# A change to a kernel

A Trainium2 kernel in raw Bass. Each change is traced through the code before it is run; then its result is given, and at the end why.

## The inputs

From the reference program:

~~~python
D_MODEL = 1024
BATCH = 1
SEQ = 256
DEPTH = 2
N_A_LAYERS = DEPTH // 2
N_B_LAYERS = DEPTH - N_A_LAYERS
PLE_DIM = 256
SSM_DIM = D_MODEL
SSM_GROUP_DIM = 16
SSM_GROUPS = SSM_DIM // SSM_GROUP_DIM
SSM_STATE = 64
SSM_CHUNK = 128
N_HEADS = 8
HEAD_DIM = 64
Q_BLOCK = 128
REL_BUCKETS = 32
REL_MAX_EXACT = REL_BUCKETS // 2
REL_MAX_DIST = 128
D_FF = 2816
CONV_WIDTH = 3
NEG_INF = -1e30
EPS = 1e-6
A_HEADS = 8
A_KV_HEADS = 2
A_WIDTH = A_HEADS * HEAD_DIM
A_KV_WIDTH = A_KV_HEADS * HEAD_DIM
IDX_HEADS = 4
IDX_DIM = 64
IDX_SCALE = (IDX_HEADS * IDX_DIM) ** -0.5
TOPK_MAX = 256
POOL_WINDOWS = (2, 4, 8, 16)
POOL_GROUP = 128
POOL_WIDTH = POOL_GROUP * len(POOL_WINDOWS)
EVEN_MIX_WIDTH = A_WIDTH + POOL_WIDTH
EVEN_IN_COLS = A_WIDTH + 2 * A_KV_WIDTH + IDX_HEADS * IDX_DIM + IDX_DIM + IDX_HEADS + POOL_WIDTH
C_HEADS = 16
C_WIDTH = C_HEADS * HEAD_DIM
D_FF_2 = -(-8 * D_MODEL // (3 * 256)) * 256
N_EVEN = (DEPTH + 1) // 2
N_ODD = DEPTH // 2
def setup_inputs(seed=0):
    out = dict(first_inputs(seed))
    for name, value in second_inputs(seed + 1).items():
        if name != "x":
            out[name + "_2"] = value
    return out
def setup_inputs(seed=0):
    import zlib
    import numpy as np
    out = dict(_drawn_inputs(seed))
    spreads = {}
    factors = {'ssm_norm': 3.835,
     'ssm_lambda_re': 8.0,
     'lambda_q1': 3.418,
     'lambda_k1': 4.62,
     'lambda_q2': 2.94,
     'lambda_k2': 4.326,
     'ple_norm': 3.691,
     'ev_q_norm_g_2': 8.0,
     'ev_k_norm_g_2': 8.0}
    for name, (base, spread) in spreads.items():
        noise = np.random.default_rng([zlib.crc32(name.encode()), seed]).standard_normal(out[name].shape)
        drawn = base * np.exp(spread * noise) if base else spread * noise
        out[name] = __import__('jax').numpy.asarray(drawn.astype(out[name].dtype))
    for name, factor in factors.items():
        out[name] = (out[name] * factor).astype(out[name].dtype)
    return out
~~~

## The kernel

This version passes the check below. Parts that the changes do not touch are left out, as marked.

~~~python
import math
from contextlib import ExitStack
import numpy as np
import concourse.bass as bass
from concourse import mybir
P = 128
D = 1024
T = 256
KT = D // P
TT = T // P
FF = 2816
STEPS = FF // (2 * P)
GROUPS, GDIM, STATE = 64, 16, 64
PAIRS = GROUPS // 2
# ... lines 15 to 20 left out
ROUND = 1.5 * 2.0 ** 23
LAM_INIT = 0.8 - 0.6 * math.exp(-0.3)
TWO_PI = 6.2831850
RING = 6
SPLIT = 3
QUARTERS = 4
STAGES = [("w_in", 4), ("glu", 8), ("ffn0", 3 * STEPS), ("ple0", 5), ("kvq", 12), ("wo", 4),
          ("ffn1", 3 * STEPS), ("ple1", 5), ("evin", 7), ("evout", 4), ("ffn2", 3 * STEPS),
          ("qkv", 12), ("out", 4), ("ffn3", 3 * STEPS)]
START, BANK, N_SLOTS, _u = {}, {}, 0, 0
for _name, _n in STAGES:
    START[_name], BANK[_name] = N_SLOTS, _u
# ... lines 33 to 49 left out
class Count:
    def __init__(self, sem):
        self.sem, self.n, self.i, self.per = sem, 0, None, 0
    def value(self):
        return self.n if self.i is None else self.i * self.per + self.n
    def enter(self, i, per):
        self.i, self.per, self.base = i, per, self.n
    def leave(self, turns):
        assert self.n - self.base == self.per, (self.n - self.base, self.per)
        self.n, self.i = self.base + self.per * turns, None
class Counts:
    def __init__(self, eng, sems):
        self.eng, self.sems, self.c = eng, sems, {}
    def of(self, name):
        if name not in self.c:
            self.c[name] = Count(self.sems(name))
        return self.c[name]
    def up(self, ins, name):
        c = self.of(name)
        c.n += 1
        ins.then_inc(c.sem, 1)
    def up_and_wait(self, ins, name):
        self.up(ins, name)
        self.eng.wait_ge(self.of(name).sem, self.of(name).value())
    def tell(self, name):
        c = self.of(name)
        c.n += 1
        self.eng.sem_inc(c.sem, 1)
    def wait(self, name, k=1):
        c = self.of(name)
        c.n += k
        self.eng.wait_ge(c.sem, c.value())
    def enter(self, i, **per):
        for name, k in per.items():
            self.of(name).enter(i, k)
        self.looped = list(per)
    def leave(self, turns):
        for name in self.looped:
            self.of(name).leave(turns)
def program(nc, a, out):
# ... lines 90 to 92 left out
    with ctx:
        def sb(name, shape, dt=f32):
            return ctx.enter_context(nc.sbuf_tensor(name, shape, dt))
        ring = sb("ring", [P, RING, 2048])
        with nc.sbuf_tensor("s5_work", [P, 2, SPLIT, 2048], f32) as s5_work:
# ... lines 98 to 106 left out
        with nc.sbuf_tensor("mix_r", [P, MIX], f32r) as mix_r:
            pass
        mix = sb("mix", [P, MIX])
        with nc.sbuf_tensor("s5_cm", [P, 2, 2, PAIRS, 32], f32) as s5_cm:
# ... lines 111 to 113 left out
        up = [ctx.enter_context(nc.psum_tensor(f"up{i}", [P, 2, T], f32)) for i in range(2)]
# ... lines 115 to 124 left out
        def sem(name):
            if name not in sems:
                sems[name] = ctx.enter_context(nc.semaphore(name))
            return sems[name]
        ring_full = [sem(f"ring_full{i}") for i in range(RING)]
        DMAS = ["par", "x", "s5_par", "s5_mat", "s5_c", "s5_t", "pe0", "pe1", "bias_oh", "bias_w",
                "bias_r", "halves", "causal", "stickmask", "outd"]
        dma = {n: sem(f"dma_{n}") for n in DMAS}
# ... lines 133 to 136 left out
                v = mix[:, at:at + n]
                if len(shape) == 2:
                    v = v.rearrange("p (a b) -> p a b", a=shape[0])
                if len(shape) == 3:
                    v = v.rearrange("p (a b c) -> p a b c", a=shape[0], b=shape[1])
                views.append(v)
                at += n
            assert at <= MIX, at
            return views
        (s_cs, s_sn, s_in, s_k0, s_y, s_tmat, s_prep, s_small, s_r) = carve(
            (PAIRS, P), (PAIRS, P), (2, 2, KT * P), (KT, P), (2, T), (P,), (3, PAIRS), (20, PAIRS), (4, P))
        def batches(v):
            return v.rearrange("p (n k a t) -> p n k a t", n=2, k=2, t=P)
        s_z, s_m = batches(s5_work[:, 0, 2]), batches(s5_work[:, 1, 2])
# ... lines 151 to 160 stand in the diff
            return v.rearrange("p (m i q) -> p m i q", m=4, i=2)
        (f_u, f_c, f_gg, f_h, f_pe) = carve((4, 258), (4, T), (2, T), (2, T), (4, T))
        gate_ps, val_ps, h_ps = side[:, 0, 0:T], side[:, 1, 0:T], side[:, 1, T:2 * T]
        (d_k, d_q, d_v, d_bias, d_tmp, d_sq, d_l, d_a, d_at, d_st, d_half) = carve(
            (KT, T), (KT, T), (TT, D), (HEADS, T), (3, 2 * T), (2, 2 * T), (2, 2 * T), (2, T),
            (2, 2 * T), (64,), (P,))
        at = KT * T * 2 + TT * D + HEADS * T + 12 * T + 8 * T + 64 + P
        d_sq_r = mix_r[:, at:at + 4 * T].rearrange("p (a b) -> p a b", a=2)
        d_half_r = mix_r[:, at + 4 * T:at + 4 * T + P]
        assert at + 4 * T + P <= MIX
        d_row = d_a.rearrange("p a b -> p (a b)")[0:HEADS, 0:384]
        d_oh = mix[0:33, 0:384 + HEADS]
        (e_v, e_k, e_q, e_pl, e_tmp, e_sq, e_l, e_a, e_at, e_mask, e_causal, e_w, e_rel, e_st, e_m8,
         e_out, e_cnt, e_pw, e_half, e_u, e_pa) = carve(
# ... lines 175 to 184 left out
        def by_parity(v):
            return v.rearrange("p (j s) -> p s j", s=2)
        def hi(name):
            return opnd[SET[name]][:, 0]
        def lo(name):
            return opnd[SET[name]][:, 1]
        block = ctx.enter_context(nc.Block())
        @block.sync
        def _(sp):
            def load(r, slot):
                sp.dma_start(ring[:, r], a["stream"][slot].rearrange("a p n -> (a p) n")).then_inc(ring_full[r], 16)
            sp.dma_start(par[:], a["par"]).then_inc(dma["par"], 16)
            sp.dma_start(x[:], a["x"]).then_inc(dma["x"], 16)
            for s in range(RING - 1):
                load(s, slice(s, s + 1))
            sp.wait_ge(sem("k0_ps"), 1)
            load(RING - 1, slice(RING - 1, RING))
            turns = N_SLOTS // RING - 1
            with sp.Fori(0, turns) as i:
                for r in range(RING):
                    sp.wait_ge(sem("w_ready"), i * RING + (r + 1))
                    load(r, bass.ds(i * RING + (RING + r), 1))
            for s in range(RING * (turns + 1), N_SLOTS):
                sp.wait_ge(sem("w_ready"), s - RING + 1)
                load(s % RING, slice(s, s + 1))
            c = Counts(sp, sem)
            for m in range(KT):
                c.wait("x_ready", 8 * 9 + 1 if m == 0 else 1)
                sp.dma_start(out[m], x[:, m]).then_inc(dma["outd"], 16)
            sp.wait_ge(dma["outd"], 16 * KT)
        @block.gpsimd
        def _(pool):
            c = Counts(pool, sem)
            def low_part(s, k=0):
                c.wait("w_hi_ready")
                r, b = (s + k) % RING, (s + k) % SPLIT
                for q in range(QUARTERS):
                    cols = slice(q * 2048 // QUARTERS, (q + 1) * 2048 // QUARTERS)
# ... lines 223 to 228 stand in the diff
                z, m = s_z[:, n % 2], s_m[:, n % 2]
                c.wait("s5_prod", 2)
                if n:
                    c.wait("s5_p", 3)
                c.up(nc.gpsimd.tensor_tensor(z[:, 0], z[:, 0], m[:, 1], ALU.add), "s5_sum")
                c.up(nc.gpsimd.tensor_tensor(z[:, 1], m[:, 0], z[:, 1], ALU.subtract), "s5_sum")
            first = START["glu"] + 2
            c.wait("w_hi_ready", first)
            c.wait("w_ready", first)
            low_part(first)
            def low_parts(first, end):
                turns = (end - first) // RING
                with pool.Fori(0, turns) as i:
                    c.enter(i, w_hi_ready=RING, w_ready=RING)
                    for k in range(RING):
                        low_part(first, k)
                    c.leave(turns)
                for s in range(first + turns * RING, end):
                    low_part(s)
            low_parts(START["glu"] + SPLIT, START["evout"] + SPLIT)
            c.wait("pool_in", 2)
            src, dst = e_u, e_pb
            for g in range(4):
                wdt = 2 ** g
                c.up_and_wait(nc.gpsimd.tensor_tensor(dst[:, g:, 16:], src[:, g:, 16:], src[:, g:, 16 - wdt:16 + T - wdt],
                                                      ALU.add), "pool_step")
                src, dst = dst, e_pa if g % 2 == 0 else e_pb
# ... lines 256 to 259 left out
            pool.wait_ge(sem("pool_step"), c.of("pool_step").value())
            c.up(nc.gpsimd.tensor_tensor(e_cnt, e_cnt, e_u[:, :, 16:], ALU.subtract), "pooled")
            low_parts(START["evout"] + SPLIT, N_SLOTS)
        @block.scalar
        def _(act):
# ... lines 265 to 267 left out
            def high_part(s, i=None):
# ... lines 269 to 272 left out
                c.up(A(w_hi[:, s % SPLIT], ring[:, s % RING], ACT.Copy), "w_hi_ready")
            def high_parts_to(s):
                while ahead[0] <= min(s, N_SLOTS - 1):
                    high_part(ahead[0])
                    ahead[0] += 1
            def new_operand(name, squares=True):
                for m in range(KT):
                    if squares:
                        c.up(A(sq[:, m], x[:, m], ACT.Square), "sq_ready")
                    c.up(A(hi(name)[:, m], x[:, m], ACT.Copy, scale=gain(name, m)), "hi_ready")
            def from_psum(name, m, src, buf, scale=1.0):
                b = buf[:, m % 2]
                if m >= 2:
                    act.wait_ge(sem("lo_ready"), KT * UNIT[name] + m - 1)
                c.up_and_wait(A(b, src, ACT.Copy, scale=scale), "act_step")
                c.up(A(hi(name)[:, m], b, ACT.Copy), "hi_ready")
            def rms(tokens=False):
                nc.scalar.preload_act_table_set("natural_log_exp_and_others")
                c.wait("ssq")
                c.up_and_wait(A(rstd[:], aux[1][:, 0:T], ACT.Ln, scale=1.0 / D, bias=eps), "act_step")
                c.up(A(rstd[:], rstd[:], ACT.Exp, scale=-0.5), "rstd")
                if tokens:
# ... lines 295 to 303 stand in the diff
            c.wait("s5_mu")
            c.up(A(w[:, 8], w[:, 1], ACT.Exp), "mag")
            c.up(A(batch_order(w[:, 9]), pair_order(w[:, 1]), ACT.Exp, scale=2.0), "mag")
            c.wait("s5_turn")
            c.up(A(w[:, 6], w[:, 4], ACT.Sin, scale=TWO_PI), "s5_sc")
# ... lines 309 to 314 stand in the diff
            for m in range(KT):
                c.up(A(sq[:, m], x[:, m], ACT.Square), "sq_ready")
            high_parts_to(2)
# ... lines 318 to 329 stand in the diff
                c.up_and_wait(A(s_cs[:, q], s_sn[:, q], ACT.Sin, scale=TWO_PI / 2), "s5_sin")
                c.up(A(s_sn[:, q], s_sn[:, q], ACT.Sin, scale=TWO_PI), "s5_sin")
                c.up_and_wait(A(s_cs[:, q], s_cs[:, q], ACT.Square), "s5_sin")
                c.up(A(s_cs[:, q], s_cs[:, q], ACT.Copy, scale=-2.0, bias=1.0), "s5_tables")
            def decay(n):
                if n:
                    c.wait("s5_scan", 2)
# ... lines 337 to 342 stand in the diff
            c.wait("k0_ps")
            act.wait_ge(sem("s5_zero"), 2)
# ... lines 345 to 354 stand in the diff
                c.up_and_wait(A(b, b, ACT.Gelu_apprx_tanh), "act_step")
                c.up(A(hi("s5")[:, m], b, ACT.Copy), "hi_ready")
            for n in range(KT):
                decay(n)
                if n >= 3 and n % 2:
                    s5_act(n - 3)
                    s5_act(n - 2)
# ... lines 362 to 370 stand in the diff
                c.up(A(hi(name)[:, m], x[:, m], ACT.Copy, scale=gain(name, m)), "hi_ready")
            for m in range(KT):
                s = START["glu"] + m
                high_parts_to(s + 2)
                act.wait_ge(sem("mm_done"), s + 1)
                c.up(A(f_gg[:, 0], up[m % 2][:, 1], ACT.Sigmoid), "gated")
                if m == KT - 1:
                    high_parts_to(s + 3)
                operand_tile("ffn0", m)
            def ffn(l, end):
                S = START[f"ffn{l}"]
                def tile(parity, part):
                    c.wait("g_ready")
                    c.up(A(f_gg[:, 0], gate_ps, ACT.Gelu_apprx_tanh if l < 2 else ACT.Silu), "gated")
                    c.wait("h_raw")
                    c.up(A(opnd[1][:, 0, 2 * parity + part], h_ps, ACT.Copy), "h_hi")
                def slot(k, i=None):
                    if i is None:
                        high_parts_to(S + k + 3)
                    else:
                        high_part(S + k + 3, i)
                    j, part = (0, k) if k < 2 else ((k + 1) // 3, (k - 2) % 3)
                    if part != 2:
                        tile(j % 2, part)
                high_parts_to(S + 2)
# ... lines 396 to 398 left out
                turns = 4 if end else 3
                with act.Fori(0, turns) as i:
# ... lines 401 to 403 left out
                    c.leave(turns)
                ahead[0] = S + 11 + 6 * turns
                for k in range(8 + 6 * turns, 32):
                    slot(k)
                if end:
                    high_parts_to(S + 34)
                    for m in range(KT):
                        operand_tile(end, m)
            def pe_operand(l):
                act.wait_ge(dma[f"pe{l}"], 16)
                for k in range(2):
                    c.up(A(opnd[1][:, 0, 6 + k], f_pe[:, k], ACT.Copy), "pe_hi")
            def ple(l, ends):
                S = START[f"ple{l}"]
                high_parts_to(S + 3)
                rms()
                for g in range(4):
# ... lines 421 to 423 left out
                    high_parts_to(S + g + 4)
# ... lines 425 to 428 left out
            def residual(name, S):
                for m in range(KT):
                    high_parts_to(S + m // 2 + (3 if m >= 6 else 2))
                    operand_tile(name, m)
            def head_norms(n, count, raw, sqb, sq_r, first, banks):
                if n < count:
# ... lines 435 to 437 left out
                    c.up_and_wait(A(sqb[:, n % 2], raw[:, n % 3], ACT.Square), "act_step")
                    if n:
                        act.wait_ge(sem("hn_ssq"), first + n)
                    c.up(A(sq_r[:, 0], sqb[:, n % 2], ACT.Copy), "hn_sq")
                if 1 <= n <= count:
# ... lines 443 to 446 left out
                    c.up_and_wait(A(b, banks[(n - 1) % 2], ACT.Ln, scale=1.0 / HD, bias=eps), "hn_ln")
                    c.up(A(b, b, ACT.Exp, scale=-0.5), "hn_rstd")
# ... lines 449 to 456 left out
            def attn_copy(n, at, per):
                nk = n % 2 + 1
                c.wait("at_ps")
                src = up[n % 2][:].rearrange("p a t -> p (a t)").rearrange("p (j k q) -> p j k q", j=per, k=4 // per)
                for j in range(per):
                    t = (n // 2) % 2
                    dst = at[:, per * t + j].rearrange("p (k q) -> p k q", k=2)[:, 0:nk, (n % 2) * P:(n % 2) * P + P]
                    c.up(A(dst, src[:, j, 0:nk], ACT.Copy), "at_sb")
# ... lines 465 to 469 left out
            high_parts_to(S + 2)
            c.wait("mix_free")
            act.dma_start(d_oh, a["bias_oh"]).then_inc(dma["bias_oh"], 16)
            act.dma_start(d_half, a["halves"]).then_inc(dma["halves"], 16)
            rms(True)
            high_parts_to(S + 3)
            c.wait("bias_sb")
            act.dma_start(a["scratch"], d_row.unsqueeze(1).broadcast_to([HEADS, P, 384])).then_inc(dma["bias_w"], 16)
            act.wait_ge(dma["halves"], 16)
            c.up(A(d_half_r, d_half, ACT.Copy), "half_r")
            for n in range(8):
                high_parts_to(S + 4 + n + 2)
# ... lines 482 to 485 left out
            high_parts_to(S + 14)
            for n in range(2 * HEADS + 10):
                if n % 2 and 7 <= n < 2 * HEADS + 7:
                    h = (n - 7) // 2
                    c.wait("pv")
                    c.up(A(sq[:, h], aux[h % 2][:, 0:T], ACT.Copy), "o_raw")
                    c.up(A(d_q[:, h], aux[h % 2][:, 0:T], ACT.Square), "o_sq")
                if n % 2 and 9 <= n < 2 * HEADS + 9:
                    h = (n - 9) // 2
                    c.wait("o_ssq")
                    c.up_and_wait(A(d_q[:, h], aux[h % 2][:, T:2 * T], ACT.Ln, scale=1.0 / P, bias=eps), "o_ln")
                    c.up(A(d_q[:, h], d_q[:, h], ACT.Exp, scale=-0.5), "o_rstd")
                if n % 2 and n >= 11:
                    c.wait("o_norm")
                    c.up(A(hi("diff")[:, (n - 11) // 2], sq[:, (n - 11) // 2], ACT.Copy, scale=sub_g), "hi_ready")
# ... lines 501 to 512 left out
            high_parts_to(S + 2)
            c.wait("mix_free")
            act.dma_start(e_half, a["halves"]).then_inc(dma["halves"], 16)
# ... lines 516 to 520 left out
            for n in range(3 + 1):
                high_parts_to(S + (3, 5, 6, 8)[n])
# ... lines 523 to 526 left out
                if n == 0:
                    act.wait_ge(dma["halves"], 32)
                    c.up(A(e_half_r, e_half, ACT.Copy), "half_r")
                head_norms(n, 3, e_tmp, e_sq, e_sq_r, 8, [aux[0], aux[1]])
            high_parts_to(S + 9)
# ... lines 532 to 546 left out
            high_parts_to(S + 2)
# ... lines 548 to 551 left out
            for s in range(S, S + 12):
                high_parts_to(s + 2)
            high_parts_to(S + 14)
            for n in range(STICKS + 5):
                if n < STICKS:
                    c.wait("z_abs")
                    t = k_t[:, n % 2]
                    c.up_and_wait(A(t, t, ACT.Exp, scale=-1.0), "act_step")
# ... lines 560 to 573 left out
        def _(dve):
            c = Counts(dve, sem)
            V = nc.vector
            def step(ins):
                c.up_and_wait(ins, "dve_step")
            def low_tile(name, m, squares=True):
                c.wait("hi_ready")
                c.up(V.scalar_tensor_tensor(lo(name)[:, m], x[:, m], gain(name, m), hi(name)[:, m].bitcast(f32),
                                            ALU.mult, ALU.subtract), "lo_ready")
                if squares:
                    add_square(m)
            def low_of(name, m, buf):
                c.wait("hi_ready")
                c.up(V.tensor_tensor(lo(name)[:, m], buf[:, m % 2], hi(name)[:, m].bitcast(f32), ALU.subtract),
                     "lo_ready")
            def add_square(m):
                c.wait("sq_ready")
                if m > 1:
                    dve.wait_ge(sem("sq_sum"), c.of("sq_sum").value())
                if m:
                    c.up(V.tensor_tensor(sq[:, 0], sq[:, 0], sq[:, m], ALU.add), "sq_sum")
            def over_rms(dst, u):
                c.up_and_wait(V.tensor_tensor(dst, up[u][:], rstd[:].unsqueeze(1).broadcast_to([P, 2, T]), ALU.mult),
# ... lines 597 to 600 left out
            TTo, STT = V.tensor_tensor, V.scalar_tensor_tensor
# ... lines 602 to 605 left out
            c.up_and_wait(TTo(w[:, 1], lr, w[:, 0], ALU.mult), "s5_mu")
            also(TTo(w[:, 2], li, w[:, 0], ALU.mult))
            step(TTo(w[:, 17], lr, lr, ALU.mult))
            also(V.tensor_scalar(w[:, 2], w[:, 2], 1.0 / (2.0 * math.pi), None, ALU.mult))
            step(TTo(w[:, 18], li, li, ALU.mult))
            also(V.tensor_scalar(w[:, 3], w[:, 2], ROUND, -ROUND, ALU.add, ALU.add))
            step(TTo(w[:, 17], w[:, 17], w[:, 18], ALU.add))
            step(TTo(w[:, 4], w[:, 2], w[:, 3], ALU.subtract))
            c.tell("s5_turn")
            also(V.tensor_scalar(w[:, 2], w[:, 4], 2.0, None, ALU.mult))
            step(V.reciprocal(w[:, 17], w[:, 17]))
            step(V.tensor_scalar(w[:, 3], w[:, 2], ROUND, -ROUND, ALU.add, ALU.add))
            step(TTo(batch_order(w[:, 5]), pair_order(w[:, 2]), pair_order(w[:, 3]), ALU.subtract))
            dve.wait_ge(dma["par"], 16)
            step(TTo(tok[:, 0:2], pcol("lam")[:, 0:2], pcol("lam")[:, 2:4], ALU.mult))
            c.up(V.tensor_scalar(sub_g, pcol("subln"), 1.0 - LAM_INIT, None, ALU.mult), "lam_prod")
            def w_low(s):
                c.wait("w_hi_ready")
                c.up(TTo(w_lo[:, s % SPLIT], ring[:, s % RING], w_hi[:, s % SPLIT].bitcast(f32), ALU.subtract), "w_ready")
            def evacuate(s):
                dve.wait_ge(sem("mm_done"), START["w_in"] + s + 1)
                dst = sq[:, 2 * s:2 * s + 2].rearrange("p a (s j) -> p a s j", s=2)
                src = up[s % 2][:].rearrange("p a (j s) -> p a s j", s=2)
# ... lines 629 to 639 stand in the diff
            w_low(0)
            c.wait("mag", 2)
            c.wait("s5_sc", 2)
            step(TTo(w[:, 16], w[:, 7], w[:, 7], ALU.mult))
            also(V.tensor_scalar(w[:, 16], w[:, 16], -2.0, 1.0, ALU.mult, ALU.add))
            step(TTo(w[:, 11], w[:, 6], w[:, 8], ALU.mult))
            also(TTo(w[:, 10], w[:, 16], w[:, 8], ALU.mult))
            step(TTo(w[:, 19], w[:, 11], li, ALU.mult))
            also(STT(w[:, 18], w[:, 10], -1.0, lr, ALU.add, ALU.mult))
            step(TTo(w[:, 2], w[:, 11], lr, ALU.mult))
            also(TTo(w[:, 18], w[:, 18], w[:, 19], ALU.add))
            step(STT(w[:, 3], w[:, 10], -1.0, li, ALU.add, ALU.mult))
            also(TTo(w[:, 12], w[:, 18], w[:, 17], ALU.mult))
            step(TTo(w[:, 2], w[:, 2], w[:, 3], ALU.subtract))
            also(TTo(w[:, 18], w[:, 12], w[:, 10], ALU.mult))
            step(TTo(w[:, 13], w[:, 2], w[:, 17], ALU.mult))
            also(TTo(w[:, 2], w[:, 12], w[:, 11], ALU.mult))
            also(TTo(w[:, 19], w[:, 13], w[:, 11], ALU.mult))
            step(TTo(w[:, 3], w[:, 13], w[:, 10], ALU.mult))
            also(TTo(w[:, 14], w[:, 18], w[:, 19], ALU.subtract))
            step(TTo(w[:, 15], w[:, 2], w[:, 3], ALU.add))
            c.wait("sq_ready", KT)
            for h in (4, 2, 1):
# ... lines 663 to 689 stand in the diff
                return table[:, 4 * n:4 * n + 4].unsqueeze(1).broadcast_to([P, 2, 4, P])
            def s5_products(n):
                if n % 2 == 0:
                    c.wait("s5_tables")
                c.wait("s5_bu")
                if n >= 2:
                    dve.wait_ge(sem("s5_p"), 3 * (n - 1))
                b = n % 2
                bu = acc[:, 2 * b:2 * b + 2].rearrange("p e (i k t) -> p k (e i) t", i=2, k=2)
                cs, sn = (both(t, n) for t in (s_cs, s_sn))
                c.up(TTo(s_z[:, b], cs, bu, ALU.mult), "s5_prod")
                c.up(TTo(s_m[:, b], sn, bu, ALU.mult), "s5_prod")
            def s5_scan(n):
                c.wait("s5_sum", 2)
                c.wait("s5_r")
                for k in range(2):
                    z = flat(s_z[:, n % 2, k])
                    ins = V.tensor_tensor_scan(z, flat(s_r), z, 0.0, ALU.mult, ALU.add)
                    c.up(ins, "s5_scan")
                dve.wait_ge(sem("s5_scan"), 2 * n + 2)
            def s5_back(n):
                if n >= 2:
                    c.wait("s5_y")
                b = n % 2
                z, sn = s_z[:, b], s_sn[:, 4 * n:4 * n + 4]
                c.up(TTo(s_pc[:, b], both(s_cs, n), z, ALU.mult), "s5_p")
                c.up(STT(s_ps[:, b, 0], z[:, 0], -1.0, sn, ALU.mult, ALU.mult), "s5_p")
                c.up(TTo(s_ps[:, b, 1], z[:, 1], sn, ALU.mult), "s5_p")
            def y_bank(m):
                return up[m % 2][:, 0] if m % 4 < 2 else side[:, m % 2, 0:T]
            def s5_output(m):
                dve.wait_ge(sem("s5_y"), 2 * (m // 2) + 2)
                if m >= 2:
                    dve.wait_ge(sem("lo_ready"), KT + m - 1)
                c.up(STT(by_parity(s_y[:, m % 2]), sq[:, m].rearrange("p (s j) -> p s j", s=2), pcol("dskip", m, 1),
                         y_bank(m).rearrange("p (s j) -> p s j", s=2), ALU.mult, ALU.add), "s5_ysum")
            def s5_low(m):
                c.wait("hi_ready")
                c.up(TTo(lo("s5")[:, m], s_y[:, m % 2], hi("s5")[:, m].bitcast(f32), ALU.subtract), "lo_ready")
# ... lines 729 to 741 left out
            w_low(START["glu"] + 1)
# ... lines 743 to 746 left out
            for m in range(KT):
                c.wait("gated")
                step(V.tensor_tensor(f_h[:, 0], up[m % 2][:, 0], f_gg[:, 0], ALU.mult))
                c.tell("up_free")
                c.up_and_wait(V.tensor_tensor(x[:, m], x[:, m], f_h[:, 0], ALU.add), "x_ready")
# ... lines 752 to 754 left out
            def ffn(l, end):
# ... lines 756 to 761 left out
                def tile(s, k, u, i, n, parity, part):
                    dve.wait_ge(sem("mm_done"), s + k + 1 if i is None else i * 6 + (s + k + 1))
                    if conv:
                        over_rms(f_u[:, 0:2, 2:258], u)
                        for t, o in ((0, gate_ps), (1, val_ps)):
# ... lines 767 to 773 left out
                            step(V.tensor_scalar(o, f_u[:, t, 2:258], w4[2], w4[3], ALU.mult, ALU.add))
                            step(V.scalar_tensor_tensor(o, f_u[:, t, 1:257], w4[1], o, ALU.mult, ALU.add))
                            ins = V.scalar_tensor_tensor(o, f_u[:, t, 0:256], w4[0], o, ALU.mult, ALU.add)
                            if t == 0:
                                c.up_and_wait(ins, "g_ready")
                            else:
                                step(ins)
                    else:
                        over_rms(side[:, :, 0:T], u)
                        c.tell("g_ready")
                    c.wait("gated")
                    c.up_and_wait(V.tensor_tensor(h_ps, f_gg[:, 0], val_ps, ALU.mult), "h_raw")
                    hh, hl = opnd[1][:, 0, 2 * parity + part], opnd[1][:, 1, 2 * parity + part]
                    c.wait("h_hi")
                    c.up_and_wait(V.tensor_tensor(hl, h_ps, hh.bitcast(f32), ALU.subtract), "h_ready")
                up0 = BANK[f"ffn{l}"]
                for j in range(3):
                    for part in range(2):
                        s = S + part if j == 0 else S + 3 * j - 1 + part
                        tile(s, 0, (up0 + part) % 2, None, 2 * j + part, j % 2, part)
                with dve.Fori(0, 4) as i:
                    c.enter(i, **(dict(dve_step=20, up_free=4, g_ready=4, gated=4, h_raw=4, h_hi=4, h_ready=4) if conv
                                  else dict(up_free=4, g_ready=4, gated=4, h_raw=4, h_hi=4, h_ready=4)))
                    for j in (3, 4):
                        for part in range(2):
                            tile(S + 8, 3 * (j - 3) + part, (up0 + part) % 2, i, 2 * j + part, j % 2, part)
                    c.leave(4)
                for m in range(KT):
                    if m % 2 == 0:
                        c.wait("acc_bank") if m < KT - 2 else dve.wait_ge(sem("mm_done"), S + 33)
                    c.up_and_wait(V.tensor_tensor(x[:, m], x[:, m], acc[:, m // 2, (m % 2) * T:(m % 2) * T + T],
                                                  ALU.add), "x_ready")
# ... lines 806 to 809 left out
            def pe_operand():
                for k in range(2):
                    c.wait("pe_hi")
                    c.up(V.tensor_tensor(opnd[1][:, 1, 6 + k], f_pe[:, k], opnd[1][:, 0, 6 + k].bitcast(f32),
                                         ALU.subtract), "pe_ready")
            def ple(l, ends):
# ... lines 816 to 818 left out
                for g in range(4):
# ... lines 820 to 822 left out
                    c.tell("ple_u")
# ... lines 824 to 826 left out
                    for e in range(2):
                        m = 2 * g + e
                        c.up_and_wait(V.tensor_tensor(x[:, m], x[:, m], f_c[:, b + e], ALU.add), "x_ready")
# ... lines 830 to 832 left out
                c.tell("mix_free")
# ... lines 834 to 836 left out
            def residual(name, S, u0):
                for g in range(4):
                    dve.wait_ge(sem("mm_done"), S + g + 1)
                    for e in range(2):
                        m = 2 * g + e
                        c.up_and_wait(V.tensor_tensor(x[:, m], x[:, m], up[(u0 + g) % 2][:, e], ALU.add), "x_ready")
                        if m:
                            low_tile(name, m - 1)
                    c.tell("up_free")
# ... lines 846 to 850 left out
            def head_raw(n, s, u, tmp):
                dve.wait_ge(sem("mm_done"), s + 1)
                over_rms(tmp[:, n % 3].rearrange("p (a t) -> p a t", a=2), u)
                c.tell("hn_raw")
            def head_low(n, sqb, sq_r):
                c.wait("hn_sq")
                c.up(V.tensor_tensor(sq_r[:, 1], sqb[:, n % 2], sq_r[:, 0].bitcast(f32), ALU.subtract), "hn_lo")
            def softmax_head(n, lbuf, st, bias):
# ... lines 859 to 863 left out
                c.up_and_wait(V.scalar_tensor_tensor(L, S2, HD ** -0.5, bias.unsqueeze(1).broadcast_to([P, 2, nk]),
                                                     ALU.mult, ALU.add), "scores_read")
                c.up(V.tensor_reduce(st[:, 40 + 2 * b:42 + 2 * b], L, AX.X, ALU.max, negate=True), "neg_max")
            def softmax_tail(n, lbuf, abuf, st, diff):
# ... lines 868 to 875 left out
                if diff:
                    step(V.tensor_scalar(L[:, 1], L[:, 1], r[:, 1:2], neg_lam, ALU.mult, ALU.mult))
                    c.up(V.scalar_tensor_tensor(abuf[:, b, 0:nk], L[:, 0], r[:, 0:1], L[:, 1], ALU.mult, ALU.add),
# ... lines 879 to 883 left out
                dve.wait_ge(sem("probs"), c.of("probs").value())
# ... lines 885 to 889 left out
            for g in range(4):
                values(S + g, (u0 + g) % 2, d_v[:, :, g * 256:(g + 1) * 256], 256)
                c.tell("up_free")
# ... lines 893 to 896 left out
            def diff_normed(n):
                c.wait("hn_rstd")
                dst = (d_k if n % 2 == 0 else d_q)[:, 2 * (n // 2):2 * (n // 2) + 2]
                c.up_and_wait(V.scalar_tensor_tensor(dst, d_tmp[:, n % 3].rearrange("p (a t) -> p a t", a=2),
# ... lines 901 to 911 left out
            for n in range(2 * HEADS + 10):
# ... lines 913 to 925 left out
                if n % 2 and n >= 11:
# ... lines 927 to 929 left out
                    c.up(V.scalar_tensor_tensor(lo("diff")[:, h], sq[:, h], sub_g, hi("diff")[:, h].bitcast(f32),
                                                ALU.mult, ALU.subtract), "lo_ready")
# ... lines 932 to 943 left out
            c.tell("up_free")
            c.wait("rstd")
            def even_normed(n):
                c.wait("hn_rstd")
                src = e_tmp[:, n % 3].rearrange("p (a t) -> p a t", a=2)
                bc = e_sq[:, n % 2].rearrange("p (a t) -> p a t", a=2)
                if n == 0:
                    c.up_and_wait(V.scalar_tensor_tensor(e_k, src[:, 0], pcol("evqk", 0, 1), bc[:, 0],
                                                         ALU.mult, ALU.mult), "qk_ready")
                else:
                    c.up_and_wait(V.scalar_tensor_tensor(e_q[:, 2 * n - 2:2 * n], src, pcol("evqk", 1, 1), bc,
                                                         ALU.mult, ALU.mult), "qk_ready")
            def pooled_slot(g):
                dve.wait_ge(sem("mm_done"), S + 6 + g)
                over_rms(e_u[:, 2 * g:2 * g + 2, 16:], (u0 + 5 + g) % 2)
                c.tell("pool_in")
            e_relu = e_at.rearrange("p a b -> p (a b)").rearrange("p (q h k) -> p q h k", q=2, h=4)
            def index(qb, between):
# ... lines 962 to 964 left out
                for h in range(4):
                    step(V.scalar_tensor_tensor(sc, e_relu[:, qb, h, 0:nk], e_w[:, qb, h:h + 1],
                                                sc if h else e_causal[:, qb, 0:nk], ALU.mult, ALU.add))
# ... lines 968 to 975 left out
                step(V.tensor_tensor(sc, sc, e_causal[:, qb, 0:nk], ALU.add))
# ... lines 977 to 987 left out
            c.tell("idx_ready")
# ... lines 989 to 1006 left out
            c.tell("mix_free")
            S, u0 = START["qkv"], BANK["qkv"]
            c.wait("rstd_tok")
            for g in range(4):
                values(S + g, (u0 + g) % 2, k_v[:, :, g * 256:(g + 1) * 256], 256)
                c.tell("up_free")
            c.wait("rstd")
            for n in range(8):
# ... lines 1015 to 1017 left out
                c.tell("stick_qk")
            dve.wait_ge(dma["stickmask"], 32)
            for n in range(STICKS + 3):
                if n < STICKS:
# ... lines 1022 to 1024 left out
                    c.up(V.scalar_tensor_tensor(k_z[:, n % 6], acc[:, n % 2, 0:384], HD ** -0.5, k_mask,
                                                ALU.mult, ALU.add), "z_sb")
                if n >= 3:
                    h = n - 3
                    c.wait("remain")
                    c.up(V.tensor_tensor(k_z[:, h % 6], k_z[:, h % 6], acc[:, 2 + h % 2, 0:384], ALU.subtract),
# ... lines 1031 to 1035 left out
                if 1 <= n <= STICKS:
                    c.wait("log1p")
                    h = n - 1
                    c.up(V.scalar_tensor_tensor(k_b[:, h % 2], k_z[:, h % 6], 0.0, k_t[:, h % 2], ALU.max, ALU.add),
# ... lines 1040 to 1047 left out
        def _(pe):
# ... lines 1049 to 1051 left out
            def slot_ready(s, i=None):
                pe.wait_ge(sem("w_ready"), s + 1 if i is None else i * 6 + (s + 1))
# ... lines 1054 to 1063 left out
            def up_slot(name, s, i=None, fresh=False, tiles=2):
# ... lines 1065 to 1067 left out
                for k in range(KT):
# ... lines 1069 to 1071 left out
                    for m in range(tiles):
                        w = slice((2 * k + m) * P, (2 * k + m + 1) * P)
# ... lines 1074 to 1079 left out
            def slot_part(name, s, o, ks):
                b = s % SPLIT
                for k in ks:
                    c.wait("hi_ready")
                    c.wait("lo_ready")
                    for m in range(2):
                        w = slice((2 * k + m) * P, (2 * k + m + 1) * P)
# ... lines 1087 to 1090 left out
            def token_slot(name, s, fresh=False):
# ... lines 1092 to 1094 left out
                for k in range(KT):
# ... lines 1096 to 1098 left out
                    for t in range(TT):
                        w = slice(2 * k * P, (2 * k + 2) * P)
                        q = slice(t * P, (t + 1) * P)
# ... lines 1102 to 1104 left out
            def down_slot(s, ops, first, last, i=None, each=False, added=None):
                slot_ready(s, i)
                b = s % SPLIT
                for m in range(KT):
                    if added is not None and m % 2 == 0:
                        pe.wait_ge(sem("x_ready"), added + m + 2)
                    for k in range(2):
                        w = slice((8 * k + m) * P, (8 * k + m + 1) * P)
# ... lines 1113 to 1124 left out
                c.up(ins, "ssq")
            pe.wait_ge(dma["par"], 16)
            c.wait("lam_prod")
            c.up(MM(aux[1][:, 0:2], ones, tok[:, 0:2], start=True, stop=True), "lam_sum")
            S = START["w_in"]
            up_slot("ssm", S, fresh=True)
            pe.wait_ge(dma["s5_mat"], 16)
            for r in range(2):
                for m in range(KT):
                    o = acc[:, 2 * r + m // 4, (m % 4) * P:(m % 4) * P + P]
                    ins = nc.tensor.transpose(o, s_in[:, 1, r, m * P:(m + 1) * P], ident)
                c.up(ins, "s5_bt_ps")
            c.wait("lam_exp")
            rms(adds=3)
# ... lines 1139 to 1151 stand in the diff
                        ins = MM(side[32 * q:32 * q + 32, 0, 32 * m:32 * m + 32], s_bt[:, r, 4 * m + q],
                                 s5_cm[:, r, 0, 4 * m + q], start=(r == 0), stop=(r == 1),
                                 tile_position=(0, 32 * q), skip_group_check=True)
            c.up(ins, "k0_ps")
            def s5_in(n):
                M, b = n // 2, n % 2
                if b == 0:
                    c.wait("up_free")
                if n >= 2:
                    c.wait("s5_prod", 2)
                for s in range(2):
                    for i in range(2):
                        for r in range(2):
                            for e in range(2):
                                q, m = 2 * b + e, 2 * M + i
                                rows = slice(32 * q, 32 * q + 32)
                                at = (2 * i + r) * P
                                ins = MM(acc[:, q, at:at + P], s_in[rows, s, r, m * P:(m + 1) * P],
# ... lines 1170 to 1172 left out
            def s5_out(n):
# ... lines 1174 to 1183 left out
                for i in range(2):
                    for k, v in enumerate((s_pc[:, n % 2, 0], s_pc[:, n % 2, 1], s_ps[:, n % 2, 1],
                                           s_ps[:, n % 2, 0])):
                        for odd in range(2):
                            for e in range(2):
                                q = 2 * b + e
                                pair, cols = 4 * (2 * M + i) + q, slice(32 * q, 32 * q + 32)
                                o = bank(i)[cols, P:T] if odd else bank(i)[cols, 1:P]
                                rhs = v[:, 2 * e + i] if odd else v[:, 2 * e + i, 0:P - 1]
                                ins = MM(o, s5_cm[:, k % 2, 1 - odd, pair], rhs, start=False, stop=(k == 3),
                                         tile_position=(0, 32 * q), skip_group_check=True)
                c.up(ins, "s5_y")
            c.wait("s5_ab_sb", 2)
            s5_in(0)
            s5_in(1)
            c.wait("k0_sb", 4)
            pe.wait_ge(sem("up_free"), 4)
            for n in range(KT):
# ... lines 1202 to 1208 stand in the diff
                    slot_part("s5", START["glu"], o, range(4))
                s5_out(n)
            S = START["glu"]
            slot_part("s5", S, o, range(4, KT))
            for m in range(1, KT):
                up_slot("s5", S + m)
            def ffn(l, name):
                S = START[f"ffn{l}"]
                assert used[0] == BANK[f"ffn{l}"]
                up_slot(name, S, fresh=True)
                rms()
                up_slot(name, S + 1)
                up_slot(name, S + 2)
                up_slot(name, S + 3)
# ... lines 1223 to 1285 left out
            def diff_scores(n):
# ... lines 1287 to 1289 left out
                for e in range(2):
                    r = slice(HD * e, HD * e + HD)
# ... lines 1292 to 1345 left out
            def index_scores(qb):
                c.wait("idx_relu" if qb else "idx_ready")
                for h in range(4):
                    r = slice(HD * (h % 2), HD * (h % 2) + HD)
# ... lines 1350 to 1365 left out
            def even_scores(n):
# ... lines 1367 to 1369 left out
                for e in range(2):
                    r = slice(HD * e, HD * e + HD)
# ... lines 1372 to 1419 left out
            for n in range(STICKS + 4):
                for h in ((0, 1) if n == 0 else (n + 1,)):
                    if h < STICKS:
                        m, r = h // 2, slice(HD * (h % 2), HD * (h % 2) + HD)
# ... lines 1424 to 1456 left out
def _up(*cols):
    w = np.concatenate(cols, axis=1)
# ... lines 1459 to 1472 left out
def _stream(i):
    s = [_up(c) for c in _pieces(i["ssm_w_in"][0])]
    glu = i["ssm_w_glu"][0]
    s += [_up(glu[:, m * P:(m + 1) * P], glu[:, D + m * P:D + (m + 1) * P]) for m in range(KT)]
# ... lines 1477 to 1514 left out
def _layout(i):
# ... lines 1516 to 1534 left out
    pairs = lambda v: v.reshape(PAIRS, P).T
    dt = np.repeat(i["ssm_log_dt"][0][:, None], STATE, axis=1)
    a["s5_par"] = np.stack([pairs(i["ssm_lambda_re"][0]), pairs(i["ssm_lambda_im"][0]), pairs(dt)], axis=1)
    b = np.zeros((4, 32, 2, KT, P), f)
    cc = np.zeros((P, 2, PAIRS, 32), f)
# ... lines 1540 to 1545 left out
    a["s5_b"], a["s5_c"] = b.reshape(P, 2, KT, P), cc
    a["tmat"] = np.broadcast_to(np.arange(P, dtype=f), (P, P))
# ... lines 1548 to 1552 left out
    a["count"] = np.broadcast_to(cnt, (P, 4, T))
    a["halves"] = np.kron(np.eye(2), np.ones((HD, HD))).astype(f)
# ... lines 1555 to 1573 left out
~~~

## The check

Each version is built for the chip and then run in the instruction-level simulator with its race detector on. The run must end, and the outputs must be finite and agree with the reference within bounds. A version can fail by a data race, a semaphore race, a deadlock, NaN or inf, wrong values, a read of memory that it has not written, or a refusal by the build. The simulator fills memory that was never written with NaN and refuses most reads of bytes that still belong to an earlier tile.

## Change 1, to the kernel above

~~~diff
--- before.py
+++ after.py
@@ -151,10 +151,14 @@
         s_pc, s_ps = batches(s5_work[:, 0, 0]), batches(s5_work[:, 1, 0])
         def flat(v):
             return v.rearrange("p a b -> p (a b)")
-        def halves(v):
-            return v.rearrange("p (k a b) -> p k a b", k=2, b=32)
-        s_craw, s_t0, s_t1 = halves(flat(s_cs)[:, 0:2048]), halves(flat(s_cs)[:, 2048:4096]), halves(flat(s_sn)[:, 0:2048])
-        s_bt, s_ab = halves(ring[:, 5]), halves(ring[:, 0])
+        def halves(v, n=32):
+            return v.rearrange("p (k a b) -> p k a b", k=2, b=n)
+        s_craw, s_cn = halves(flat(s_cs)[:, 2048:4096]), halves(flat(s_sn)[:, 2048:3072], GDIM)
+        s_t0, s_t1 = halves(flat(s_sn)[:, 3072:4096], GDIM), halves(ring[:, 0, 0:1024], GDIM)
+        s_bt, s_bn = halves(ring[:, 5]), halves(ring[:, 0, 1024:2048], GDIM)
+        s_ab = s_in[:, 0].rearrange("p k (a b) -> p k a b", b=32)
+        def own(v, h):
+            return v[STATE * h:STATE * h + STATE], slice(GDIM * h, GDIM * h + GDIM)
         def batch_order(v):
             return v.rearrange("p (m q i) -> p m i q", m=4, i=2)
         def pair_order(v):
@@ -223,6 +227,8 @@
                     ins = nc.gpsimd.tensor_tensor(w_lo[:, b, cols], ring[:, r, cols], w_hi[:, b, cols].bitcast(f32),
                                                   ALU.subtract)
                 c.up(ins, "w_ready")
+            c.up(nc.gpsimd.memset(s5_cm[:], 0.0), "s5_clear")
+            c.up(nc.gpsimd.memset(s_ab, 0.0), "s5_clear")
             c.up(nc.gpsimd.memset(s_k0, 0.0), "s5_zero")
             c.up(nc.gpsimd.memset(s_r[:, :, 0:1], 0.0), "s5_zero")
             for n in range(KT):
@@ -295,9 +301,7 @@
                     c.up_and_wait(A(tok[:, 2:4], aux[0][:, 0:2], ACT.Ln, scale=1.0 / D, bias=eps), "act_step")
                     c.up(A(tok[:, 2:4], tok[:, 2:4], ACT.Exp, scale=-0.5), "rstd_tok")
             act.dma_start(s_prep, a["s5_par"]).then_inc(dma["s5_par"], 16)
-            act.dma_start(s_in[:, 1], a["s5_b"].rearrange("p r m t -> p r (m t)")).then_inc(dma["s5_mat"], 16)
             act.dma_start(s_tmat, a["tmat"]).then_inc(dma["s5_t"], 16)
-            act.dma_start(s_craw, a["s5_c"]).then_inc(dma["s5_c"], 16)
             act.wait_ge(dma["s5_par"], 16)
             w = s_small
             c.up(A(w[:, 0], s_prep[:, 2], ACT.Exp), "dt")
@@ -309,6 +313,8 @@
             c.up(A(w[:, 7], w[:, 4], ACT.Sin, scale=TWO_PI / 2), "s5_sc")
             act.wait_ge(dma["par"], 16)
             act.wait_ge(dma["x"], 16)
+            act.dma_start(s_in[:, 1], a["s5_b"].rearrange("p r m t -> p r (m t)")).then_inc(dma["s5_mat"], 16)
+            act.dma_start(s_craw, a["s5_c"]).then_inc(dma["s5_c"], 16)
             for m in range(KT):
                 c.up(A(hi("ssm")[:, m], x[:, m], ACT.Copy, scale=gain("ssm", m)), "hi_ready")
             high_parts_to(0)
@@ -318,12 +324,21 @@
             for r in range(2):
                 c.wait("s5_bt_ps")
                 src = acc[:, 2 * r:2 * r + 2].rearrange("p a (b c) -> p (a b) c", c=32)
+                if r == 0:
+                    act.wait_ge(sem("w_ready"), 1)
+                for h in range(2):
+                    part, cols = own(src, h)
+                    c.up(A(own(s_bn, h)[0][:, r], part[:, :, cols], ACT.Copy, scale=1.0 - 2.0 * r), "s5_bn")
                 c.up(A(s_bt[:, r], src, ACT.Copy, scale=1.0 - 2.0 * r), "s5_bt")
             c.wait("lam_sum")
             c.up(A(lam_e, aux[1][:, 0:2], ACT.Exp), "lam_exp")
             c.wait("eps")
             rms()
             high_parts_to(3)
+            act.wait_ge(dma["s5_c"], 16)
+            for h in range(2):
+                part, cols = own(s_craw, h)
+                c.up(A(own(s_cn, h)[0], part[:, :, :, cols], ACT.Copy), "s5_cn")
             def s5_tables(g):
                 q = slice(8 * g, 8 * g + 8)
                 c.wait("s5_frac")
@@ -337,6 +352,8 @@
                 src = w[:, 9, 4 * n:4 * n + 4].unsqueeze(2).broadcast_to([P, 4, P - 1])
                 c.up(A(s_r[:, :, 1:P], src, ACT.Copy), "s5_r")
             s5_tables(0)
+            s5_tables(1)
+            high_parts_to(START["glu"])
             for r in range(2):
                 c.wait("s5_ab_ps")
                 c.up(A(s_in[:, 0, r], acc[:, 2 * r:2 * r + 2].rearrange("p a b -> p (a b)"), ACT.Copy), "s5_ab_sb")
@@ -345,10 +362,8 @@
             for q in range(4):
                 r = slice(32 * q, 32 * q + 32)
                 c.up(A(s_k0[r, :, r], side[r, 0, 0:T].rearrange("p (m c) -> p m c", c=32), ACT.Copy), "k0_sb")
-            for g in range(1, 4):
-                s5_tables(g)
-                if g == 2:
-                    high_parts_to(START["glu"])
+            s5_tables(2)
+            s5_tables(3)
             def s5_act(m):
                 c.wait("s5_ysum")
                 b = s_y[:, m % 2]
@@ -362,9 +377,8 @@
             act.wait_ge(sem("s5_p"), 3 * KT)
             high_parts_to(START["glu"] + 1)
             s5_act(KT - 2)
-            act.wait_ge(sem("s5_y"), KT)
+            s5_act(KT - 1)
             high_parts_to(START["glu"] + 2)
-            s5_act(KT - 1)
             def operand_tile(name, m):
                 c.wait("x_ready")
                 c.up(A(sq[:, m], x[:, m], ACT.Square), "sq_ready")
@@ -629,11 +643,22 @@
                 r = by_parity(rstd[:]).unsqueeze(1).broadcast_to([P, 2, 2, P])
                 c.up_and_wait(TTo(dst, src, r, ALU.mult), "up_free")
             def complex_product(dst0, dst1, src, f0, f1, op0, op1, name):
-                g0, g1 = (w[:, f].unsqueeze(1).unsqueeze(3).broadcast_to([P, 2, PAIRS, 32]) for f in (f0, f1))
+                g0, g1 = (w[:, f].unsqueeze(1).unsqueeze(3).broadcast_to([P, 2, PAIRS, GDIM]) for f in (f0, f1))
                 also(TTo(s_t0, src, g0, ALU.mult))
                 step(TTo(s_t1, src, g1, ALU.mult))
-                c.up(TTo(dst0, s_t0[:, 0], s_t1[:, 1], op0), name)
-                c.up_and_wait(TTo(dst1, s_t1[:, 0], s_t0[:, 1], op1), name)
+                for h in range(2):
+                    t0, t1 = own(s_t0, h)[0], own(s_t1, h)[0]
+                    (d0, cols), (d1, _) = own(dst0, h), own(dst1, h)
+                    c.up(TTo(d0[:, :, cols], t0[:, 0], t1[:, 1], op0), name)
+                    c.up(TTo(d1[:, :, cols], t1[:, 0], t0[:, 1], op1), name)
+                dve.wait_ge(sem(name), c.of(name).value())
+            def turns(g):
+                q = slice(8 * g, 8 * g + 8)
+                step(TTo(s_cs[:, q], s_tmat.unsqueeze(1).broadcast_to([P, 8, P]),
+                         w[:, 5, q].unsqueeze(2).broadcast_to([P, 8, P]), ALU.mult))
+                step(V.tensor_scalar(s_sn[:, q], s_cs[:, q], ROUND, -ROUND, ALU.add, ALU.add))
+                step(TTo(s_sn[:, q], s_cs[:, q], s_sn[:, q], ALU.subtract))
+                c.tell("s5_frac")
             dve.wait_ge(dma["x"], 16)
             for m in range(KT):
                 low_tile("ssm", m, squares=False)
@@ -663,27 +688,25 @@
                 c.up_and_wait(TTo(sq[:, 0:h], sq[:, 0:h], sq[:, h:2 * h], ALU.add), "sq_sum")
             w_low(1)
             w_low(2)
-            dve.wait_ge(dma["s5_c"], 16)
-            c.wait("s5_bt", 2)
-            complex_product(s_ab[:, 0], s_ab[:, 1], s_bt, 10, 11, ALU.add, ALU.subtract, "s5_ab")
+            dve.wait_ge(dma["s5_t"], 16)
+            turns(0)
+            turns(1)
+            c.wait("s5_clear", 2)
+            c.wait("s5_bn", 4)
+            complex_product(s_ab[:, 0], s_ab[:, 1], s_bn, 10, 11, ALU.add, ALU.subtract, "s5_ab")
             c.wait("lam_exp")
             step(TTo(neg_lam, little[:, 4:5], little[:, 3:4], ALU.subtract))
             step(V.tensor_scalar(neg_lam, neg_lam, -LAM_INIT, None, ALU.add))
             c.wait("rstd")
             evacuate(0)
             w_low(3)
-            complex_product(s5_cm[:, 0, 0], s5_cm[:, 1, 0], s_craw, 12, 13, ALU.subtract, ALU.add, "s5_cm")
+            c.wait("s5_cn", 2)
+            complex_product(s5_cm[:, 0, 0], s5_cm[:, 1, 0], s_cn, 12, 13, ALU.subtract, ALU.add, "s5_cm")
             evacuate(1)
-            complex_product(s5_cm[:, 0, 1], s5_cm[:, 1, 1], s_craw, 14, 15, ALU.subtract, ALU.add, "s5_cm")
+            complex_product(s5_cm[:, 0, 1], s5_cm[:, 1, 1], s_cn, 14, 15, ALU.subtract, ALU.add, "s5_cm")
             evacuate(2)
-            dve.wait_ge(dma["s5_t"], 16)
-            for g in range(4):
-                q = slice(8 * g, 8 * g + 8)
-                step(TTo(s_cs[:, q], s_tmat.unsqueeze(1).broadcast_to([P, 8, P]),
-                         w[:, 5, q].unsqueeze(2).broadcast_to([P, 8, P]), ALU.mult))
-                step(V.tensor_scalar(s_sn[:, q], s_cs[:, q], ROUND, -ROUND, ALU.add, ALU.add))
-                step(TTo(s_sn[:, q], s_cs[:, q], s_sn[:, q], ALU.subtract))
-                c.tell("s5_frac")
+            turns(2)
+            turns(3)
             w_low(START["glu"])
             evacuate(3)
             def both(table, n):
@@ -1139,13 +1162,14 @@
             up_slot("ssm", S + 1)
             up_slot("ssm", S + 2)
             up_slot("ssm", S + 3)
-            c.wait("s5_ab", 2)
+            c.wait("s5_ab", 4)
+            c.wait("s5_bt", 2)
             for r in range(2):
                 for m in range(KT):
                     o = acc[:, 2 * r + m // 4, (m % 4) * P:(m % 4) * P + P]
                     ins = nc.tensor.transpose(o, s_ab[:, r, 4 * m:4 * m + 4].rearrange("p a b -> p (a b)"), ident)
                 c.up(ins, "s5_ab_ps")
-            c.wait("s5_cm", 2)
+            c.wait("s5_cm", 4)
             for m in range(KT):
                 for r in range(2):
                     for q in range(4):
@@ -1202,7 +1226,7 @@
                 if n + 2 < KT:
                     s5_in(n + 2)
                 if n == 0:
-                    c.wait("s5_cm", 2)
+                    c.wait("s5_cm", 4)
                 if n == KT - 1:
                     c.wait("s5_ysum", 2)
                     o = begin_slot(START["glu"])
~~~

### Trace

**Step 1. The hunks in order.**
- Views: `s_craw` moves to `s_cs` floats 2048:4096. `s_cn` takes `s_sn` 2048:3072 and `s_t0` takes `s_sn` 3072:4096. `s_t1` takes `ring[:, 0, 0:1024]` and `s_bn` takes `ring[:, 0, 1024:2048]`. `s_ab` becomes `s_in[:, 0]`. `own` gives 64 rows and 16 columns.
- Pool: memsets of `s5_cm` and `s_ab`, with two counts of `s5_clear`.
- Act DMAs: `s5_b` and `s5_c` are issued later.
- Act: `s5_bn` copies (4 counts), a wait on `w_ready` 1, and `s5_cn` copies (2 counts).
- Act order: `s5_tables(1)` and `high_parts_to(START["glu"])` move forward, tables 2 and 3 follow `k0_sb`.
- Act tail: the `s5_y` wait goes and `s5_act(KT - 1)` comes first.
- DVE: `complex_product` is compact, with four counts per call, and `turns(g)` is split 0, 1 / 2, 3.
- PE: waits `s5_ab` 4, `s5_bt` 2, `s5_cm` 4 and 4.

**Step 2. Shapes and counts.** `ring[:, 0, 0:1024]` viewed with k=2, b=16 gives [P, 2, 32, 16], which matches the broadcast `[P, 2, PAIRS, GDIM]`. For h=1, `own` starts at row 64 in source, temporaries and destination alike, so the two SBUF inputs of each DVE operation share a quadrant. Each call counts 2 x 2 = 4. There is one `s5_ab` call (PE waits 4) and two `s5_cm` calls (PE waits 4, then 4 more at n == 0). `s5_bn` is 2 per r, 4 in all, and DVE waits 4. `s5_cn` is 2 and 2. All agree.

**Step 3. Zero blocks.** Are the columns that `own` skips ever written? `memset(s5_cm[:], 0.0)` and `memset(s_ab, 0.0)` write them, and DVE passes `c.wait("s5_clear", 2)` before the first product. PE waits `s5_ab` 4, so it sees them by way of DVE. The memset of `s5_cm` is earlier than its former first write. The allocation lines 111 to 113 are left out, so its neighbours in memory cannot be listed. `s_ab` is half 0 of `s_in`, while the `s5_b` DMA fills half 1: disjoint.

**Step 4. `s_ab` being overwritten.** Act writes `s_in[:, 0, r]` after `s5_ab_ps` for r. That count hangs on the last transpose of r, and MATMULs complete in program order by the Trainium skill's TensorE page. For r=0 the remaining transposes read `s_ab[:, 1]`, which is disjoint. Closed.

**Step 5. PSUM `acc`.** The second transposes overwrite banks that Act read for `s_bt` and `s_bn`. PE has `c.wait("s5_bt", 2)`, and `s5_bn` reaches it through DVE's wait and `s5_ab`. The same `s5_bt` wait covers the k0 matmuls' reads of `ring[:, 5]`.

**Step 6. Table region.** `turns(0)` and `turns(1)` write q 0:16, floats 0:2048 of `s_cs` and `s_sn`. `s_craw`, `s_cn` and `s_t0` all lie above 2048. `turns(2)` writes `s_cs` 2048:3072 over `s_craw`: its reader on Act is finished, because DVE passed `c.wait("s5_cn", 2)`. It writes `s_sn` over `s_cn`, which the products read; each product ends in `dve.wait_ge(sem(name), ...)`. Closed.

**Step 7. Deadlock.** Act's `w_ready` 1 comes from `w_low(0)`, which DVE runs before `c.wait("mag", 2)` and which needs only `high_parts_to(0)`. `s5_tables(0)` and `(1)` need `s5_frac`, told before `s5_bn` is waited for on DVE. DVE's `s5_cn` wait needs Act to pass `rms()` and slot 3; neither asks for the cm product. PE needs `s5_ab` before its second transposes, and Act's `s5_ab_ps` wait stands after `s5_cn`. `high_parts_to(4)` needs an earlier w_in matmul, which PE runs before `s5_ab`. No cycle appears.

**Step 8. Act tail.** Slot 6 (`glu` + 2) uses split 0, the index also used by `s_pc` and `s_ps`. The removed wait was `s5_y` 8. Now `s5_act(KT - 1)` waits for the last `s5_ysum`, and `s5_output(7)` had `wait_ge(s5_y, 2*3 + 2 = 8)`. The order survives through DVE.

**Step 9. Ring slot 0, first uses.** Act writes `s_bn` there after `w_ready` 1, so `w_low(0)` has read the slot, and the `w_hi` copy of slot 0 precedes it. The `s5_ab` product and the first `s5_cm` product write and read `s_t1` there. Who refills the slot, and when? SP does `sp.wait_ge(sem("k0_ps"), 1)`, `load(RING - 1, ...)`, then turn i=0, r=0: `wait_ge(w_ready, 0*6 + 1)` and `load(0, slot 6)`. `w_ready` is already at least 1, so `k0_ps` is the only effective gate.

**Step 10. Does `k0_ps` cover all users of `s_t1`?** PE runs `c.wait("s5_cm", 4)`, the k0 matmuls, `c.up(ins, "k0_ps")`. The value 4 is reached when the first cm product ends. DVE then runs `evacuate(1)` and the second product:

`complex_product(s5_cm[:, 0, 1], s5_cm[:, 1, 1], s_cn, 14, 15, ...)`

It writes `s_t1` = `ring[:, 0, 0:1024]` through `step(TTo(s_t1, src, g1, ALU.mult))` and reads it four times. PE waits for its counts (`s5_cm` 8) only at n == 0 in the output loop, past `k0_ps`. `evacuate(1)` waits on `mm_done` and holds back DVE.

**Step 11. Any other order?** SP's path to the slot 6 load is `k0_ps`, the issue of load 5, and `w_ready` >= 1. None follows the second product. In the other direction DVE waits for neither `k0_ps` nor `ring_full0` before `s_t1`. Lines 1139 to 1151 stand in the diff and show no further wait. The DMA write of slot 6 over all 2048 floats and DVE's write and reads of floats 0:1024 are therefore unordered. The old temporaries lay in `s_cs` and `s_sn`, while the old `s_ab` in ring slot 0 was last read by transposes before `k0_ps`. That protection does not extend to a temporary reused later.

**Step 12. Consequence.** If the DMA lands late, slot 6 weights remain correct; if it lands in between, either the weights or the `s5_cm` factors are spoiled. The values depend on timing; the lack of order does not.

**Step 13. Weighing.** Counts, shapes, zero blocks and the tail order hold. The one fault is the second cm product's `s_t1` in ring slot 0 against the load of stream slot 6, gated only by the first product through `k0_ps`. The race detector should report it before any output is compared. What could spare it is a detector that judges by actual overlap in time. The forecast is a data race.

Verdict before the run: it fails with a data race (chance of passing: 8 in 100).

### Result

The version failed with a data race.

~~~text
RaceCondition: Single-core race (core 0)
WRITE(ring) without proper synchronization with prior op READ(ring) which is DVE instruction #73, but this WRITE is only synchronized with DVE instructions through #70. The current op is SDMA packets on HWDGE queue of SP (qSPDynamicHW) engines 0,1,2,3,4,5,6,7,8,9,10,11,12,13,14,15 (#8 on engine 0).
Prior Instruction I-2199 : DVE TensorTensor wait:S[dve_step]>=44 out=[dt.float32@s5_cm_set+1024:[[4096, 64], [32, 32], [1, 16]]] in=[dt.float32@mix_set+7168:[[15264, 64], [1, 512]], dt.float32@ring_set+512:[[12288, 64], [1, 512]]] op=AluOpType.subtract  update:S[s5_cm]++1
Current Instruction I-77 :  SP DMACopy out=[dt.float32@ring_set:[[12288, 128], [1, 2048]], R64[SP_bcreg0_lo:SP_bcreg0_hi]] in=[dt.float32@in_stream_set:R[SP_tmp_75][[2048, 128], [1, 2048]], R64[SP_bcreg0_lo:SP_bcreg0_hi]] queue=qSPDynamicHW mode=Copy oob_is_err=True cce_op=AluOpType.bypass single_packet=False ant_dge_precooked=True  update:S[ring_full0]+=16
~~~

## Trying a fix

Steps 9 to 11 found this fault. Instruction I-2199 (#73) is the second product's first subtraction: `s5_cm_set+1024` is `s5_cm[:, 0, 1]`, `ring_set+512` is `s_t1[:, 1]`. I-77 is the slot 6 load, ordered only behind DVE #70. SP must also wait for `s5_cm` 8.

~~~diff
--- before.py
+++ after.py
@@ -204,4 +204,5 @@
             sp.wait_ge(sem("k0_ps"), 1)
             load(RING - 1, slice(RING - 1, RING))
+            sp.wait_ge(sem("s5_cm"), 8)
             turns = N_SLOTS // RING - 1
             with sp.Fori(0, turns) as i:
~~~

Two calls of four counts make 8 the final value of `s5_cm`, so every write and read of `s_t1` precedes the load of slot 6, and no later increment disturbs the wait. The second product needs `evacuate(1)`, `s_cn` and early ring slots, never slot 5 or 6, so no cycle should form. Load 5 keeps its old gate. The remaining risk is a hidden second race, perhaps from the early memset of `s5_cm`, whose neighbours are not printed. Chance of passing: 87 in 100.

The patched version passed the check.

The run confirms that the SP wait ends the reported race, and the check found no second fault behind it; the patched version was not run on a chip. The patch cures the fault: each of the four counts it adds comes from a reader of `s_t1`, so the load of slot 6 waits for no count that it does not need. It gives up the overlap of the slot 6 load with the second product, and holds every later ring load behind it. A free place for `s_t1` outside `ring` would remove the race as well; that was not tried.

## Why change 1 failed

A DMA may overwrite bytes that a compute engine has read or written only after a wait or an explicit drain that covers their last earlier read and write. The rule follows from the code and the message; the Trainium skill's overview says that engines synchronize only through semaphores, so a chip could also read slot 6 weights as factors, or spoil the weights; not run. Before the change the second product's temporaries lay in `s_cs` and `s_sn`, which no ring load touches.

The trace in hindsight. Step 10 decided it, with step 9 for the gate and step 11 for the missing path. Recounted, these hold: `s5_bn` 4, `s5_cn` 2, `s5_ab` 4, `s5_cm` 4 + 4, `s5_y` 8, table regions at 2048. Step 7 leans partly on left-out lines for the slot 4 copy, and step 3 leaves the neighbours of `s5_cm` open. The patched version passed with only the SP wait added, so for the simulator the doubts about deadlock, zero blocks and the moved tail are settled. Step 12's spoiled values were not run.

To carry over. When a change moves a temporary into a ring slot that a DMA refills, list every use of the temporary and check that the refill's waits cover the last one, not only the first use or the slot's old tenant.
